# A change to a kernel

A Trainium2 kernel in Tile. Each change is traced through the code before it is run; then its result is given, and at the end why.

## The inputs

From the reference program:

~~~python
D_MODEL = 1024
BATCH = 1
SEQ = 512
DEPTH = 1
DEC_BATCH = 8
DEC_SEQ = 1
PAST_LEN = 2048
PAGE_SIZE = 128
SSM_WIDTH = D_MODEL
SSM_GROUP = 16
SSM_GROUPS = SSM_WIDTH // SSM_GROUP
SSM_STATE = 64
SSM_CHUNK = 128
DT_MIN = 0.001
DT_MAX = 0.1
HEAD_DIM = 64
HEADS_PER_GROUP = 4
DIL_WINDOWS = (128, 512, 2048)
DIL_RATES = (1, 4, 16)
N_DIL_GROUPS = 3
ATTN_HEADS = N_DIL_GROUPS * HEADS_PER_GROUP
ATTN_WIDTH = ATTN_HEADS * HEAD_DIM
SLOT_WIDTH = HEADS_PER_GROUP * HEAD_DIM
Q_BLOCK = 128
ALIBI_MAX_EXP = 8.0
D_FF = 2816
RMS_EPS = 1e-6
IN_WIDTH = SSM_WIDTH + 3 * ATTN_WIDTH + 2 * D_MODEL
kernel_name = "hybrid_s5_dilated_attn_macaron_step"
F32 = jnp.float32
~~~

The reference program's inputs, by name, type and shape:

~~~text
x_prompt: float32 [1, 512, 1024]
x_sample: float32 [8, 1, 1024]
state_ssm_re: float32 [1, 8, 64, 64]
state_ssm_im: float32 [1, 8, 64, 64]
cache_kv_w128: float32 [1, 8, 128, 2, 4, 64]
cache_kv_w512: float32 [1, 8, 512, 2, 4, 64]
cache_kv_w2048: float32 [1, 8, 2048, 2, 4, 64]
ffn1_norm: float32 [1, 1024]
ffn1_w_gate: float32 [1, 1024, 2816]
ffn1_w_up: float32 [1, 1024, 2816]
ffn1_w_down: float32 [1, 2816, 1024]
mix_norm: float32 [1, 1024]
w_in: float32 [1, 1024, 5376]
ssm_lambda_re: float32 [1, 64, 64]
ssm_lambda_im: float32 [1, 64, 64]
ssm_b_re: float32 [1, 64, 64, 16]
ssm_b_im: float32 [1, 64, 64, 16]
ssm_c_re: float32 [1, 64, 16, 64]
ssm_c_im: float32 [1, 64, 16, 64]
ssm_d: float32 [1, 1024]
ssm_log_dt: float32 [1, 64]
w_glu: float32 [1, 1024, 1024]
q_gain: float32 [1, 64]
k_gain: float32 [1, 64]
w_proj_a: float32 [1, 1024, 1024]
w_proj_b: float32 [1, 256, 1024]
w_out: float32 [1, 1024, 1024]
ffn2_norm: float32 [1, 1024]
ffn2_w_gate: float32 [1, 1024, 2816]
ffn2_w_up: float32 [1, 1024, 2816]
ffn2_w_down: float32 [1, 2816, 1024]
~~~

## The kernel

This version passes the check below. Parts that the changes do not touch are left out, as marked.

~~~python
import math
from contextlib import ExitStack
import numpy as np
import concourse.bass as bass
import concourse.tile as tile
from concourse import mybir
from concourse.masks import make_identity
F32 = mybir.dt.float32
F32R = mybir.dt.float32r
I32 = mybir.dt.int32
AF = mybir.ActivationFunctionType
ALU = mybir.AluOpType
AX = mybir.AxisListType
PSUM = bass.MemoryType.PSUM
DRAM = bass.MemoryType.DRAM
D = 1024
DFF = 2816
NT = 520
H = 260
QW = 130
KB = 8
FB = 22
PARTS = ((0, 8), (8, 15), (15, 22))
NP = 32
CW = 144
NC = 136
LENS = (128, 512, 2048)
DILS = (1, 4, 16)
EPS = 1e-6
MAGIC = 12582912.0
WARM = 2
FIRST = (8, 0, 9, 1, 2, 10, 3, 11, 4, 5, 12, 6, 7)
K1 = 5
EARLY = 2
ENTER = 2
RB = 7
SC = 1.85
LV = (21, 22, 22, 24, 25, 25, 26, 26)
NB = (16, 17, 17, 17, 18, 18, 19, 20, 21, 22, 22, 22, 22)
AT = (23, 24, 26, 27, 27, 28, 28, 29, 29, 30, 30, 31, 31, 31, 32, 32, 33, 35, 37)
KS = (22, 23, 23, 24, 26, 26, 27, 28)
SM = (31, 31, 36, 39, 39)
YB = (29, 29, 29, 29, 29, 31, 31, 33)
NL = 12
KV = 8
GA = 3
WIN_ORDER = (8, 9, *range(8), *range(10, 42))
WR, WS, AHEAD = 2, 3, 3
def build(tc, A):
    nc = tc.nc
    V, S, G, T = nc.vector, nc.scalar, nc.gpsimd, nc.tensor
    dma = nc.sync.dma_start
    put = nc.scalar.dma_start
    later = nc.gpsimd.dma_start
    ctx = ExitStack()
    def pool(stack, name, bufs=1, space=None):
        kw = {} if space is None else {"space": space}
        return stack.enter_context(tc.tile_pool(name=name, bufs=bufs, **kw))
    cp = pool(ctx, "cp")
    wp = pool(ctx, "wp")
    xp = pool(ctx, "xp")
    tp = pool(ctx, "tp")
    dp = pool(ctx, "dp", space=DRAM)
    s1p = pool(ctx, "s1p", bufs=2, space=PSUM)
    uD = dp.tile([KB, 128, 4, CW], F32, name="uD")
    xD = dp.tile([KB, 128, NT], F32, name="xD")
    gD = dp.tile([16, 128, NT], F32, name="gD")
    pD = dp.tile([128, NP, 2, 64], F32, name="pD")
    qD = dp.tile([128, NP, 3, 64], F32, name="qD")
    kD = dp.tile([D, 112], F32, name="kD")
    yD = dp.tile([NP, 2, 16, 4, NC], F32, name="yD")
    qkD = dp.tile([8, 1536], F32, name="qkD")
    vD = dp.tile([8, 768], F32, name="vD")
    tD = dp.tile([2, 512, 8], F32, name="tD")
    rD = dp.tile([3, NT], F32, name="rD")
    hD = dp.tile([24, NT], F32, name="hD")
    wD = dp.tile([4, 1024], F32, name="wD")
    snD = dp.tile([8, 12], F32, name="snD")
    pnD = dp.tile([32, 3], F32, name="pnD")
    state = {"big": None}
    def col(name, shape, ap):
        t = cp.tile(shape, F32, name=name)
        dma(t, ap)
        return t
    def cache_moves():
        for g in (2, 1, 0):
            n = (LENS[g] - 1) * 512
            for b in range(8):
                src = A[f"kv{g}"][b].rearrange("w f -> (w f)")[512:]
                dst = A[f"okv{g}"][b].rearrange("w f -> (w f)")[0:n]
                rows = 512 if g == 2 else 128
                w = n // rows
                src = src.rearrange("(a w) -> a w", w=w)
                dst = dst.rearrange("(a w) -> a w", w=w)
                for a in range(0, rows, 128):
                    yield dst[a:a + 128], src[a:a + 128]
    copies = cache_moves()
    def behind(t):
        pace = tp.tile([1, 2], F32, name="pace", tag="pace", bufs=2)
        ins = G.tensor_copy(pace[0:1, 0:1], t[0:1, 0:1])
        return tc.issue_after(ins.ins)
    def move_rows(t):
        mv = next(copies, None)
        if mv is not None:
            with behind(t):
                later(mv[0], mv[1])
    def units():
        for wg, wu, wd in (("wg1", "wu1", "wd1"), ("wg2", "wu2", "wd2")):
            for m0, m1 in PARTS:
                for m in range(m0, m1):
                    yield A[wg][m]
                    yield A[wu][m]
                for m in range(KB):
                    yield A[wd][m, :, m0 * 128:m1 * 128]
            if wg == "wg1":
                for m in WIN_ORDER:
                    yield A["win"][m]
                for m in range(KB):
                    yield A["wglu"][m]
                for m in range(KB):
                    yield A["wpb"][m]
                    yield A["wpa"][m]
                for m in range(KB):
                    yield A["wout"][m]
    class Ring:
        def __init__(self, tiles):
            self.tiles, self.i = tiles, 0
        def next(self):
            t = self.tiles[self.i % len(self.tiles)]
            self.i += 1
            return t
    stream, ahead = units(), []
    raws = Ring([wp.tile([128, 1024], F32, name=f"wr{i}") for i in range(WR)])
    whs = Ring([wp.tile([128, 1024], F32R, name=f"wh{i}") for i in range(WS)])
    wls = Ring([wp.tile([128, 1024], F32R, name=f"wl{i}") for i in range(WS)])
    def wsplit(raw, h, l):
        S.activation(h, raw, AF.Copy)
        V.tensor_tensor(l, raw, h, ALU.subtract)
    def wfetch():
        ap = next(stream, None)
        if ap is None:
            return
        n = ap.shape[1]
        raw = raws.next()
        dma(raw[:, 0:n], ap)
        h, l = whs.next(), wls.next()
        wsplit(raw[:, 0:n], h[:, 0:n], l[:, 0:n])
        ahead.append([(h[:, c:c + 512], l[:, c:c + 512]) for c in range(0, n, 512)])
    def whalf(i, c):
        if c == 0:
            start.append((next(stream), raws.next(), whs.next(), wls.next()))
            ahead.append([])
        ap, *tiles_ = start[i]
        raw, h, l = (t[:, c:c + 512] for t in tiles_)
        dma(raw, ap[:, c:c + 512])
        wsplit(raw, h, l)
        ahead[i].append((h, l))
    start = []
    def wnext():
        while len(ahead) < AHEAD:
            n = len(ahead)
            wfetch()
            if len(ahead) == n:
                break
        return ahead.pop(0)
    def bigs(stack, name, n):
        p = pool(stack, name, space=PSUM)
        return Ring([p.tile([128, 2, 512], F32, name=f"{name}{i}") for i in range(n)])
    def big():
        return state["big"].next()
    def mark(i):
        tc.stamp_issue_order_token(i.ins, "products")
    def mm(ps, w, xs, k0=0, k1=None, cut=H, halves=(0, 1), between=None):
        n = len(xs)
        for k in range(k0, n if k1 is None else k1):
            xh, xl = xs[k]
            wh, wl = w[k // 4]
            c = slice(k % 4 * 128, (k % 4 + 1) * 128)
            for j, (a, b) in enumerate(((wh, xh), (wh, xl), (wl, xh))):
                for hf in halves:
                    x = b[:, cut:NT] if hf else b[:, 0:cut]
                    i = T.matmul(ps[:, hf, 0:x.shape[1]], lhsT=a[:, c], rhs=x,
                                 start=k == 0 and j == 0, stop=k == n - 1 and j == 2)
                    mark(i)
            if between is not None and k % 2:
                next(between, None)
    def two(t):
        return t.rearrange("p (a b) -> p a b", a=2)
    def pv(ps):
        return ps[:, :, 0:H]
    def tmp(tag, bufs=2):
        return tp.tile([128, NT], F32, name="t_" + tag, tag=tag, bufs=bufs)
    def rsqrt(y, v, t, q):
        V.tensor_scalar(t.bitcast(I32), v.bitcast(I32), 1, None, op0=ALU.logical_shift_right)
        V.tensor_scalar(y.bitcast(I32), t.bitcast(I32), -1.0, float(0x5F3759DF), op0=ALU.mult, op1=ALU.add)
        V.tensor_scalar(v, v, -0.5, None, op0=ALU.mult)
        for _ in range(3):
            V.tensor_tensor(q, y, y, ALU.mult)
            V.tensor_tensor(q, q, v, ALU.mult)
            V.scalar_tensor_tensor(y, q, 1.5, y, op0=ALU.add, op1=ALU.mult)
    class Norm:
        def __init__(self, wi):
            self.wi = wi
            self.xs = []
            self.sq = []
        def add(self, x, squares=True):
            m = len(self.xs)
            w = wn[:, self.wi * KB + m:self.wi * KB + m + 1]
            xh = xp.tile([128, NT], F32R, name="xh", tag="xh", bufs=KB)
            xl = xp.tile([128, NT], F32R, name="xl", tag="xl", bufs=KB)
            S.activation(xh, x, AF.Copy, scale=w)
            V.scalar_tensor_tensor(xl, x, w, xh, op0=ALU.mult, op1=ALU.subtract)
            self.xs.append((xh, xl))
            if squares:
                self.add_square(x)
        def add_square(self, x):
            if not self.sq:
                self.acc = tp.tile([128, NT], F32, name="acc", tag="acc", bufs=1)
                S.activation(self.acc, x, AF.Square)
            else:
                sq = tmp("sq")
                S.activation(sq, x, AF.Square)
                V.tensor_tensor(self.acc, self.acc, sq, ALU.add)
            self.sq.append(x)
        def finish(self, mark=lambda i: None, urgent=False):
            self.Q = tp.tile([128, QW], F32, name="Rq", tag="Rq", bufs=1)
            ps = s1p.tile([128, 512], F32, name="s1")
# ... lines 228 to 232 left out
            R = tp.tile([128, NT], F32, name="R", tag="R", bufs=1)
# ... lines 234 to 238 left out
            for hf in range(2):
                ps = s1p.tile([128, 512], F32, name="s1")
# ... lines 241 to 245 left out
    def split(pool_, th, tl, src, bufs, scale=None):
        h = pool_.tile([128, NT], F32R, name=th, tag=th, bufs=bufs)
        l = pool_.tile([128, NT], F32R, name=tl, tag=tl, bufs=bufs)
        if scale is None:
            S.activation(h, src, AF.Copy)
            V.tensor_tensor(l, src, h, ALU.subtract)
        else:
            S.activation(h, src, AF.Copy, scale=scale)
            V.scalar_tensor_tensor(l, src, scale, h, op0=ALU.mult, op1=ALU.subtract)
        return h, l
# ... lines 256 to 300 left out
    ones = cp.tile([128, 32], F32, name="ones")
    V.memset(ones, 1.0)
    ps = s1p.tile([128, 512], F32, name="s1")
# ... lines 304 to 306 left out
    X = [pf.tile([128, NT], F32, name="x", tag="x", bufs=KB) for m in range(KB)]
# ... lines 308 to 314 left out
    ident = cp.tile([128, 128], F32, name="ident")
# ... lines 316 to 330 left out
    def ssm_build():
        t32 = lambda name: sb.tile([128, NP], F32, name=name)
# ... lines 333 to 335 left out
        for g2 in range(2):
            src = A["log_dt"]
            dma(ldt[g2 * 64:(g2 + 1) * 64], bass.AP(tensor=src.tensor, offset=src.offset + g2 * NP, ap=[[0, 64], [1, NP]]))
        bre, bim, cre, cim = (sb.tile([128, NP, 16], F32, name=n) for n in ("bre", "bim", "cre", "cim"))
        for t, n in ((bre, "b_re"), (bim, "b_im"), (cre, "c_re"), (cim, "c_im")):
            dma(t, A[n].rearrange("p (a b) -> p a b", b=16))
        zer = sb.tile([16, 48], F32, name="zer")
        G.memset(zer, 0.0)
        later(kD.rearrange("(a c) f -> c a f", c=16)[:, :, 0:48], zer.unsqueeze(1).broadcast_to([16, 64, 48]))
        dsk = sb.tile([128, KB], F32, name="dsk")
        dma(dsk, A["dskip"])
        eye = sb.tile([128, 16], F32, name="eye")
# ... lines 348 to 350 left out
        def exp(out, x):
            V.tensor_scalar(a, x, -87.0, 88.0, op0=ALU.max, op1=ALU.min)
            V.tensor_scalar(b, a, 1.4426950408889634, MAGIC, op0=ALU.mult, op1=ALU.add)
            V.tensor_scalar(b, b, -MAGIC, None, op0=ALU.add)
            V.scalar_tensor_tensor(a, b, -0.693359375, a, op0=ALU.mult, op1=ALU.add)
            V.scalar_tensor_tensor(a, b, 2.12194440054690583e-4, a, op0=ALU.mult, op1=ALU.add)
            V.tensor_scalar(c, a, 1.0 / 5040, None, op0=ALU.mult)
            for n in (720, 120, 24, 6, 2, 1):
                V.scalar_tensor_tensor(c, c, 1.0 / n, a, op0=ALU.add, op1=ALU.mult)
            V.tensor_scalar(e.bitcast(I32), b, 8388608.0, 127 * 8388608.0, op0=ALU.mult, op1=ALU.add)
            V.scalar_tensor_tensor(out, c, 1.0, e, op0=ALU.add, op1=ALU.mult)
# ... lines 362 to 391 left out
        wq = [sb.tile([128, NP, 5], F32, name=n) for n in ("wqr", "wqi")]
        wr = [wq[0][:, :, t] for t in range(5)]
        wi = [wq[1][:, :, t] for t in range(5)]
        V.memset(wr[0], 1.0)
        V.memset(wi[0], 0.0)
        V.scalar_tensor_tensor(wr[1], e, 1.0, b, op0=ALU.add, op1=ALU.mult)
        V.tensor_tensor(wi[1], c, b, ALU.mult)
        V.tensor_scalar(a, wr[1], -1.0, None, op0=ALU.add)
        V.tensor_tensor(b, lr, lr, ALU.mult)
        V.tensor_tensor(c, lim, lim, ALU.mult)
        V.tensor_tensor(b, b, c, ALU.add)
        V.reciprocal(b, b)
        fr, fi = t32("fr"), t32("fi")
        V.tensor_tensor(c, a, lr, ALU.mult)
        V.tensor_tensor(e, wi[1], lim, ALU.mult)
        V.tensor_tensor(c, c, e, ALU.add)
        V.tensor_tensor(fr, c, b, ALU.mult)
        V.tensor_tensor(c, wi[1], lr, ALU.mult)
        V.tensor_tensor(e, a, lim, ALU.mult)
        V.tensor_tensor(c, c, e, ALU.subtract)
        V.tensor_tensor(fi, c, b, ALU.mult)
        yield
        def cmul(orr, oi, ar, ai, br, bi, t1, t2):
            V.tensor_tensor(t1, ar, br, ALU.mult)
            V.tensor_tensor(t2, ai, bi, ALU.mult)
            V.tensor_tensor(orr, t1, t2, ALU.subtract)
            V.tensor_tensor(t1, ar, bi, ALU.mult)
            V.tensor_tensor(t2, ai, br, ALU.mult)
            V.tensor_tensor(oi, t1, t2, ALU.add)
        cmul(wr[2], wi[2], wr[1], wi[1], wr[1], wi[1], a, b)
        cmul(wr[3], wi[3], wr[2], wi[2], wr[1], wi[1], a, b)
        cmul(wr[4], wi[4], wr[2], wi[2], wr[2], wi[2], a, b)
        xr, xi = wr[4], wi[4]
        for W in (W4, W32):
            V.tensor_copy(W[0][:, 0], xr)
            V.tensor_copy(W[0][:, 1], xr)
            V.tensor_scalar(W[1][:, 0], xi, -1.0, None, op0=ALU.mult)
            V.tensor_copy(W[1][:, 1], xi)
            if W is W4:
                for sq in (t32("w8r"), t32("w8i")), (t32("w16r"), t32("w16i")), (t32("w32r"), t32("w32i")):
                    cmul(*sq, xr, xi, xr, xi, a, b)
                    xr, xi = sq
        V.tensor_copy(A1[:, 0], wr[1])
        V.tensor_copy(A1[:, 1], wi[1])
        yield
        brr, bri = (sb.tile([128, NP, 16], F32, name=n) for n in ("brr", "bri"))
        t1 = sb.tile([128, 640], F32, name="st1")
        t2 = sb.tile([128, 640], F32, name="st2")
        v3 = lambda t: t[:, 0:512].rearrange("p (a b) -> p a b", b=16)
        bc = lambda t: t.unsqueeze(2).broadcast_to([128, NP, 16])
        cmul(brr, bri, bc(fr), bc(fi), bre, bim, v3(t1), v3(t2))
        yield
        pb = [sb.tile([128, 8, 4, 16], F32, name=n) for n in ("pbr", "pbi")]
        qb = [sb.tile([128, 8, 5, 16], F32, name=n) for n in ("qbr", "qbi")]
        bb2 = [sb.tile([128, 8, 2, 16], F32, name=n) for n in ("bpr", "bpi")]
        for t in bb2:
            G.memset(t, 0.0)
        for qt in range(4):
            pr = slice(qt * 8, qt * 8 + 8)
            t1v = t1[:, 0:512].rearrange("p (a s c) -> p a s c", s=4, c=16)
            t2v = t2[:, 0:512].rearrange("p (a s c) -> p a s c", s=4, c=16)
            def wrev(t):
                w = t[:, pr, 0:4]
                r = bass.AP(tensor=w.tensor, offset=w.offset + 3, ap=[list(w.ap[0]), list(w.ap[1]), [-1, 4], [0, 16]])
                return r
            bb = lambda t: t[:, pr].unsqueeze(2).broadcast_to([128, 8, 4, 16])
            for o, (x0, x1), op in ((pb[0], (brr, bri), ALU.subtract), (pb[1], (bri, brr), ALU.add)):
                V.tensor_tensor(t1v, wrev(wq[0]), bb(x0), ALU.mult)
                V.tensor_tensor(t2v, wrev(wq[1]), bb(x1), ALU.mult)
                V.tensor_tensor(o, t1v, t2v, op)
                yield
            for ri in range(2):
                ps = s1p.tile([128, 512], F32, name="s1")
                for j in range(4):
                    T.transpose(ps[:, j * 128:(j + 1) * 128], pb[ri][:, j * 2:j * 2 + 2].rearrange("p a s c -> p (a s c)"), ident)
                st = sb.tile([128, 512], F32, name="pst", bufs=2)
                S.activation(st, ps, AF.Copy)
                for a in range(2):
                    for g2 in range(2):
                        r = slice(g2 * 64, g2 * 64 + 64)
                        put(pD[r, qt * 8 + a:qt * 8 + 8:2, ri], st[a * 64:a * 64 + 64].rearrange("p (a b) -> p a b", b=128)[:, :, r])
                yield
            t1v = t1[:, 0:640].rearrange("p (a s c) -> p a s c", s=5, c=16)
            t2v = t2[:, 0:640].rearrange("p (a s c) -> p a s c", s=5, c=16)
            cb = lambda t: t[:, pr].unsqueeze(2).broadcast_to([128, 8, 5, 16])
            wb = lambda t: t[:, pr].unsqueeze(3).broadcast_to([128, 8, 5, 16])
            for o, (x0, x1), op in ((qb[0], (cre, cim), ALU.subtract), (qb[1], (cim, cre), ALU.add)):
                V.tensor_tensor(t1v, wb(wq[0]), cb(x0), ALU.mult)
                V.tensor_tensor(t2v, wb(wq[1]), cb(x1), ALU.mult)
                if op == ALU.add:
                    V.tensor_scalar(t1[:, 0:640], t1[:, 0:640], -1.0, None, op0=ALU.mult)
                    op = ALU.subtract
                V.tensor_tensor(o, t1v, t2v, op)
                yield
            for ri in range(2):
                dma(qD[:, pr, ri], qb[ri].rearrange("p a s c -> p a (s c)")[:, :, 16:80])
                for g2 in range(2):
                    r = slice(g2 * 64, g2 * 64 + 64)
                    S.activation(bb2[ri][r, :, g2], (brr, bri)[ri][r, pr], AF.Copy)
            for u in range(2):
                ps = s1p.tile([128, 512], F32, name="s1")
                for ri in range(2):
                    for j in range(4):
                        T.matmul(ps[j * 32:j * 32 + 32, 0:64], lhsT=bb2[ri][:, u * 4 + j].rearrange("p h c -> p (h c)"),
                                 rhs=qb[ri][:, u * 4 + j, 0:4].rearrange("p s c -> p (s c)"), start=ri == 0, stop=ri == 1)
                ks = sb.tile([128, 64], F32, name="ks", bufs=2)
                S.activation(ks, ps[:, 0:64], AF.Copy)
                m = qt * 2 + u
                V.scalar_tensor_tensor(ks[:, 0:16], eye, dsk[:, m:m + 1], ks[:, 0:16], op0=ALU.mult, op1=ALU.add)
                dma(kD[m * 128:(m + 1) * 128, 48:112], ks)
            yield
        kv_ = kD.rearrange("(a h c) f -> c a h f", h=2, c=16)
        for g2 in range(2):
            for s in range(4):
                r0 = g2 * 64 + s * 16
                later(qD[r0:r0 + 16, :, 2], kv_[:, :, g2, (3 - s) * 16:(3 - s) * 16 + 64])
        yield
    W4, W32 = ([cp.tile([128, 2, NP], F32, name=f"{n}{i}") for i in range(2)] for n in ("W4", "W32"))
    A1 = cp.tile([128, 2, NP], F32, name="A1")
    building = ssm_build()
    def fill1():
        next(building, None)
    hold = {}
    def last1(m, c, x):
        if m == 0:
            hold["n"] = Norm(1)
        x = X[m]
        dma(xD[m], x)
        hold["n"].add(x)
    ffn(pf, n1.xs, R1, X, last1, fill1, first)
    for _ in building:
        pass
    ffn1.close()
    mid = ExitStack()
    bigB = ExitStack()
    state["big"] = bigs(bigB, "bigB", 2)
    sps = ExitStack()
    sp = pool(sps, "sp", bufs=2, space=PSUM)
    qkp = pool(mid, "qkp")
    atp = pool(mid, "atp")
    n2 = hold["n"]
    R2 = n2.finish(urgent=True)
    sel = atp.tile([128, 46], F32, name="sel")
    dma(sel, A["sel"])
    ss = sp.tile([128, 512], F32, name="sb", tag="sb")
    qk = []
    def qk_block(b, between=None):
        ps = big()
        mm(ps, wnext(), n2.xs, between=between)
        t = qkp.tile([128, NT], F32, name="qk", tag="qk", bufs=12)
        S.activation(two(t), pv(ps), AF.Copy)
        qk.append(t)
        sq = tmp("sq")
        S.activation(sq, t, AF.Square)
        for q in range(4):
            T.matmul(ss[q * 32:q * 32 + 24, 0:QW], lhsT=sel[:, 22 - 2 * b:46 - 2 * b], rhs=sq[:, q * QW:(q + 1) * QW],
                     start=b == 0, stop=b == 11)
    qk_block(0)
    qk_block(1)
    ssm = ExitStack()
    smp = pool(ssm, "smp")
    NH = NP // 2
    XS = [smp.tile([128, 2, NH, 145], F32, name=f"XS{h}") for h in range(2)]
    x0 = tmp("G")[:, 0:NP * 16].rearrange("p (r x) -> p r x", r=2)
    for ri, n in enumerate(("x0_re", "x0_im")):
        dma(x0[:, ri], A[n])
    for h in range(2):
        S.activation(XS[h][:, :, :, 0:8], x0.rearrange("p r (a b) -> p r a b", b=8)[:, :, h * NH:(h + 1) * NH], AF.Copy)
        V.memset(XS[h][:, :, :, 8:9], 0.0)
    def uload(u):
        t = smp.tile([128, 4, CW], F32, name="ut", tag="ut", bufs=2)
        later(t, uD[u])
        return t
    mts = Ring([smp.tile([128, 12, 128], F32, name=f"mt{i}") for i in range(3)])
    for t in mts.tiles:
        G.memset(t[0:64, :, 64:128], 0.0)
        G.memset(t[64:128, :, 0:64], 0.0)
    def mload(ap, u, q):
        n = ap.shape[2]
        t = mts.next()
        for g2 in range(2):
            r = slice(g2 * 64, g2 * 64 + 64)
            q(t[r, 0:4 * n, r], ap[r, u * 4:u * 4 + 4].rearrange("p a n c -> p (a n) c"))
        return t
    def bank():
        return s1p.tile([128, 512], F32, name="s1")[:, 0:3 * NC].rearrange("p (a b) -> p a b", b=NC)
    def entry():
        for u in range(NP // 4):
            ut, mp = uload(u), mload(pD, u, dma)
            for a in range(4):
                p = u * 4 + a
                ps = bank()
                for ri in range(2):
                    mark(T.matmul(ps[:, ri], lhsT=mp[:, a * 2 + ri], rhs=ut[:, a, 8:CW], start=True, stop=True))
                S.activation(XS[p // NH][:, :, p % NH, 9:145], ps[:, 0:2], AF.Copy)
                yield
    entering = entry()
    def scan(h):
        X, pr = XS[h], slice(h * NH, (h + 1) * NH)
        sums = smp.tile([128, 2, NH, 16], F32, name="sums", tag="sums", bufs=2)
        def swap(x):
            return bass.AP(tensor=x.tensor, offset=x.offset + x.ap[1][0],
                           ap=[list(x.ap[0]), [-x.ap[1][0], 2]] + [list(d) for d in x.ap[2:]])
        def advance(out, W, x, add):
            n = 1 if len(x.shape) == 3 else x.shape[3]
            t1, t2 = (tmp(t)[:, 0:2 * NH * n] for t in "ST")
            w = [c[:, :, pr] for c in W]
            if n == 1:
                t1, t2 = (t.rearrange("p (r a) -> p r a", r=2) for t in (t1, t2))
            else:
                w = [c.unsqueeze(3).broadcast_to([128, 2, NH, n]) for c in w]
                t1, t2 = (t.rearrange("p (r a b) -> p r a b", r=2, b=n) for t in (t1, t2))
            V.tensor_tensor(t1, w[0], x, ALU.mult)
            V.tensor_tensor(t2, w[1], swap(x), ALU.mult)
            V.tensor_tensor(t1, t1, t2, ALU.add)
            V.tensor_tensor(out, add, t1, ALU.add)
        def at(j):
            return X[:, :, :, 8 + j:8 + j + 121:8]
        for j in range(1, 8):
            advance(sums, W4, sums if j > 1 else at(1), at(1 + j))
            yield
        for b in range(16):
            advance(X[:, :, :, 16 + 8 * b], W32, X[:, :, :, 8 + 8 * b], sums[:, :, :, b])
            if b % 2:
                yield
        for j in range(7):
            advance(at(j + 1), W4, at(j), at(j + 1))
            yield
        x0 = [X[:, ri, :, 0:8] for ri in range(2)]
        xn = [X[:, ri, :, 137:145] for ri in range(2)]
        t = tmp("S")[:, 0:8 * NH].rearrange("p (a b) -> p a b", b=8)
        ab = lambda ri: A1[:, ri, pr].unsqueeze(2).broadcast_to([128, NH, 8])
        for o, a, b, op in ((0, 0, 0, ALU.add), (0, 1, 1, ALU.subtract), (1, 0, 1, ALU.add), (1, 1, 0, ALU.add)):
            V.tensor_tensor(t, ab(a), x0[b], ALU.mult)
            V.tensor_tensor(xn[o], xn[o], t, op)
        o = tmp("G")[:, 0:18 * NH].rearrange("p (r a b) -> p r a b", r=2, b=9)
        S.activation(o, X[:, :, :, 136:145], AF.Copy)
        for ri in range(2):
            later(A["ostate"][ri][:, pr], o[:, ri])
        yield
    def scans():
        lo, hi = scan(0), scan(1)
        for order in ((lo,) * 7, (lo, hi) * 8, (lo, hi) * 7 + (hi,), (lo,), (hi,) * 8):
            for x in order:
                next(x, None)
                yield
    scanning = scans()
    paced = {"n": 0, "s": 0}
    side = []
    def pace(n=1):
        paced["n"] += n
        while paced["s"] < paced["n"] * SC:
            next(scanning, None)
            paced["s"] += 1
        for at, it in side:
            while at and at[0] <= paced["n"]:
                at.pop(0)
                next(it)
    def leave():
        for u in range(NP // 4):
            mt, ut, ps = mload(qD, u, later), uload(u), big()
            X, p0 = XS[u * 4 // NH], u * 4 % NH
            for a in range(4):
                p = p0 + a
                out = ps[:, a // 2, a % 2 * NC:(a % 2 + 1) * NC]
                mark(T.matmul(out, lhsT=mt[:, a * 3], rhs=X[:, 0, p, 0:NC], start=True, stop=False))
                mark(T.matmul(out, lhsT=mt[:, a * 3 + 1], rhs=X[:, 1, p, 0:NC], start=False, stop=False))
                mark(T.matmul(out, lhsT=mt[:, a * 3 + 2], rhs=ut[:, a, 0:NC], start=False, stop=True))
            S.activation(X[:, 0, p0:p0 + 4, 0:NC].rearrange("p (x a) b -> p x a b", x=2),
                         ps[:, :, 0:2 * NC].rearrange("p x (a b) -> p x a b", b=NC), AF.Copy)
            if u % 2 == 1:
                p = u * 4 - 4
                for g2 in range(2):
                    for t in range(4):
                        r0 = g2 * 64 + t * 16
                        dma(yD[p:p + 8, g2, :, t].rearrange("a k j -> k a j"), X[r0:r0 + 16, 0, p0 - 4:p0 + 4, 0:NC])
            yield
    leaving = leave()
    side.append((list(LV), leaving))
    us = Ring([atp.tile([128, 576], F32, name="us", tag="p", bufs=2).rearrange("p (s t) -> p s t", t=CW) for _ in range(2)])
    for t in us.tiles:
        G.memset(t, 0.0)
    for m in range(KB):
        ps = big()
        mm(ps, wnext(), n2.xs, between=entering if m > ENTER else None)
        u = us.next()
        for hf, c0, c1 in ((0, 0, 256), (0, 256, 260), (1, 260, 384), (1, 384, 512)):
            o = u[:, c0 // 128:(c1 + 127) // 128, 8 + c0 % 128:8 + (c1 - 1) % 128 + 1]
            src = ps[:, hf, c0 - hf * H:c1 - hf * H]
            r = R2[:, c0:c1]
            if c1 - c0 > 128:
                src, r = (x.rearrange("p (a b) -> p a b", b=128) for x in (src, r))
            else:
                o = o[:, 0]
            V.tensor_tensor(o, src, r, ALU.mult)
        for o in (u[:, 0, 0:8], u[:, 3, NC:CW]):
            V.tensor_tensor(o, ps[:, 1, 512 - H:520 - H], R2[:, 512:520], ALU.mult)
        for s in range(4):
            o = uD[m]
            dma(bass.AP(tensor=o.tensor, offset=o.offset + s * 16 * 4 * CW, ap=[[64 * 4 * CW, 2], [CW, 64], [1, CW]]), u[:, s])
        if m > 5:
            pace()
    Rt = atp.tile([128, 8], F32, name="Rt")
    def columns():
        for r in range(4):
            later(Rt[r * 32:r * 32 + 32, 0:4], rD[1, r * 128:r * 128 + 128].rearrange("(i a) -> a i", a=32))
        later(Rt[:, 4:8], rD[1, 0:512].rearrange("(r n) -> n r", r=4))
    for b in range(2, 12):
        qk_block(b, entering)
        if b == RB:
            with behind(qk[b]):
                columns()
        pace()
    nq = atp.tile([128, 576], F32, name="nq", tag="p", bufs=2)
    rv, rt, rq, rs = (nq[:, i * QW:(i + 1) * QW] for i in range(4))
    V.memset(rv, 1.0)
    for q in range(4):
        r = slice(q * 32, q * 32 + 24)
        V.scalar_tensor_tensor(rv[r], ss[r, 0:QW], 1.0 / 64, n2.Q[r], op0=ALU.mult, op1=ALU.mult)
    V.tensor_tensor(rv, rv, n2.Q, ALU.mult)
    V.tensor_scalar(rv, rv, EPS, None, op0=ALU.add)
    rsqrt(rs, rv, rt, rq)
    V.tensor_tensor(rs, rs, n2.Q, ALU.mult)
    for q in range(4):
        dma(hD[:, q * QW:(q + 1) * QW], rs[q * 32:q * 32 + 24])
    def tiles(t):
        return t.rearrange("p (i r a) -> p r i a", r=4, a=32)
    def mixed(t, r):
        return t.rearrange("p (r i a) -> p r i a", r=r, a=32)
    OB = atp.tile([128, 2, 2, 512], F32, name="OB")
    room = OB.rearrange("p a l t -> p (a l t)")
    hole = {"t": room[:, 0:NT]}
    norms = [room[:, (1 + i) * NT:(2 + i) * NT] for i in range(2)]
    last = [room[:, 3 * NT:3 * NT + 96], room[:, 3 * NT + 96:3 * NT + 144]]
    def spread(b):
        for x in range(2):
            dma(norms[b % 2][x * 64:x * 64 + 64], hD[2 * b + x:2 * b + x + 1].broadcast_to([64, NT]))
    def normalise(b):
        t, o, n, gain = qk[b], qk[b], norms[b % 2], gains[:, b // 6:b // 6 + 1]
        def scaled(x, y, z):
            V.scalar_tensor_tensor(x, y, gain, z, op0=ALU.mult, op1=ALU.mult)
        if b % 6 > 1:
            scaled(o[:, 0:512], n[:, 0:512], t[:, 0:512])
        else:
            o, hole["t"] = hole["t"], t
            qk[b] = o
            if b < 6:
                y, z = (x[:, 0:512].rearrange("p (r n) -> p r n", r=4) for x in (n, t))
                scaled(o[:, 0:512].rearrange("p (n r) -> p r n", r=4), y, z)
            else:
                for r in range(4):
                    scaled(tiles(o[:, 0:512])[:, r], *(mixed(x[:, 0:512], 4)[:, r] for x in (n, t)))
        scaled(last[0][:, b::12], n[:, 512:NT], t[:, 512:NT])
        if b < 10:
            spread(b + 2)
        if b >= 6:
            later(A["okT"][b - 6], qk[b][:, 0:512])
    def gate(i):
        ps = big()
        mm(ps, wnext(), n2.xs)
        t = tmp("sq")
        S.activation(two(t), pv(ps), AF.Copy)
        put(gD[i], t)
    def tokens(x):
        n = 96 - 48 * x
        pt = s1p.tile([128, 512], F32, name="s1")
        T.transpose(pt[0:n, 0:128], last[x], ident)
        o = atp.tile([128, 576], F32, name="tok", tag="p", bufs=2)[0:n, 0:128]
        S.activation(o, pt[0:n, 0:128], AF.Copy)
        later((qkD, vD)[x].rearrange("s (b f) -> (s b) f", f=128), o)
        for g in range(3):
            later(A[f"okv{g}"][:, LENS[g] - 1, x * 256:(x + 1) * 256], sampled[1 + x][:, g * 256:(g + 1) * 256])
    sampled = qkD[:, 0:768], qkD[:, 768:1536], vD
    def normal():
        for b in range(2):
            spread(b)
        for b in range(12):
            normalise(b)
            if b == 7:
                S.activation(hole["t"][:, 0:512], qk[0][:, 0:512], AF.Copy)
                qk[0] = hole["t"]
            yield
        tokens(0)
        yield
    side.append((list(NB), normal()))
    vt = atp.tile([128, 4, 768], F32, name="vt")
    for b in range(6):
        ps = big()
        mm(ps, wnext(), n2.xs, cut=256 if b < 2 else H)
        v = tmp("sq")
        if b < 2:
            for hf in range(2):
                S.activation(tiles(v[:, 0:512])[:, hf * 2:hf * 2 + 2], mixed(ps[:, hf, 0:256], 2), AF.Copy)
            S.activation(v[:, 512:520], ps[:, 1, 256:264], AF.Copy)
        else:
            S.activation(two(v), pv(ps), AF.Copy)
        pt = s1p.tile([128, 512], F32, name="s1")
        for r in range(4):
            T.transpose(pt[:, r * 128:(r + 1) * 128], v[:, r * 128:(r + 1) * 128], ident)
        for r in range(4):
            x = r if b < 2 else r + 4
            S.activation(vt[:, r, b * 128:(b + 1) * 128], pt[:, r * 128:(r + 1) * 128], AF.Copy, scale=Rt[:, x:x + 1])
        V.tensor_tensor(last[1][:, b::6], v[:, 512:520], R2[:, 512:520], ALU.mult)
        if b == 5:
            tokens(1)
        pace()
    later(A["ovt"].rearrange("r p f -> p r f"), vt)
    dist = atp.tile([128, 512], F32, name="dist")
    dma(dist, A["dist"])
    own, oth = (atp.tile([128, 2, 16, 2], F32, name=n) for n in ("own", "oth"))
    ob = []
    def attention(r):
        qc = slice(r * 128, (r + 1) * 128)
        lo = 0 if r else 128
        for hp in range(2):
            pair = [sp.tile([128, 512], F32, name="sb", tag="sb") for _ in range(2)]
            for g in range(3):
                for h2 in range(2):
                    pr = slice(h2 * 64, h2 * 64 + 64)
                    q, k = qk[g * 2 + hp], qk[6 + g * 2 + hp]
                    if g == 0:
                        o, kc = pair[h2][:, lo:256], slice(r * 128 - 128 + lo, r * 128 + 128)
                    else:
                        o, kc = pair[h2][:, 128 + g * 128:256 + g * 128], qc
                    T.matmul(o, lhsT=q[pr, qc], rhs=k[pr, kc], start=True, stop=True)
            pTs = []
            for h2 in range(2):
                h = hp * 2 + h2
                slope = -(2.0 ** (-8.0 * (h + 1) / 12))
                p = atp.tile([128, 576], F32, name="p", tag="p", bufs=2)[:, 0:512]
                V.scalar_tensor_tensor(p[:, lo:512], dist[:, lo:512], slope, pair[h2][:, lo:512], op0=ALU.mult, op1=ALU.add)
                st = own[:, :, r * 4 + h]
                if lo:
                    for l in range(2):
                        V.tensor_reduce(st[:, l, 0:1], p[:, (256 if l else lo):256 + l * 256], AX.X, ALU.max, negate=True)
                else:
                    V.tensor_reduce(st[:, :, 0], p.rearrange("p (l k) -> p l k", l=2), AX.X, ALU.max, negate=True)
                for l in range(2):
                    x = p[:, (256 if l else lo):256 + l * 256]
                    S.activation(x, x, AF.Exp, bias=st[:, l, 0:1], accum_out=st[:, l, 1:2])
                j0 = lo // 128
                pT = atp.tile([128, 4, 128], F32, name="pT", tag="pT", bufs=2)
                pt = s1p.tile([128, 512], F32, name="s1")
                for j in range(j0, 4):
                    T.transpose(pt[:, j * 128:(j + 1) * 128], p[:, j * 128:(j + 1) * 128], ident)
                S.activation(pT[:, j0:4], pt[:, lo:512].rearrange("p (a b) -> p a b", b=128), AF.Copy)
                pTs.append(pT)
                if h2:
                    po = s1p.tile([128, 512], F32, name="s1")
                    for j in range(j0, 4):
                        l, kt = j // 2, r if j > 1 else r - 1 + j
                        for x in range(2):
                            c = (j - 1 if l else 0) * 256 + (hp * 2 + x) * 64
                            T.matmul(po[x * 64:x * 64 + 64, l * 128:l * 128 + 128], lhsT=vt[:, kt, c:c + 64], rhs=pTs[x][:, j],
                                     start=j in (j0, 2), stop=j % 2 == 1)
                    S.activation(OB[:, hp, :, qc], po[:, 0:256].rearrange("p (l q) -> p l q", l=2), AF.Copy)
                yield
    def exchange():
        def nat(x):
            return x.rearrange("(r n) x -> n r x", r=4)
        def mix(x):
            return x.rearrange("(n r) x -> n r x", r=4)
        for l, v in ((0, nat), (1, mix)):
            later(v(tD[l]), own[:, l].rearrange("p (r h) x -> p r (h x)", r=4))
        for l, v in ((0, nat), (1, mix)):
            later(oth[:, l].rearrange("p (r h) x -> p r (h x)", r=4), v(tD[1 - l]))
    def combine():
        w = atp.tile([128, 3, 2, 16], F32, name="w")
        V.tensor_tensor(w[:, 0], own[:, :, :, 0], oth[:, :, :, 0], ALU.min)
        V.tensor_tensor(w[:, 1], w[:, 0], own[:, :, :, 0], ALU.subtract)
        V.tensor_tensor(w[:, 2], w[:, 0], oth[:, :, :, 0], ALU.subtract)
        S.activation(w[:, 1:3], w[:, 1:3], AF.Exp)
        V.tensor_tensor(w[:, 0], w[:, 1], own[:, :, :, 1], ALU.mult)
        V.tensor_tensor(w[:, 2], w[:, 2], oth[:, :, :, 1], ALU.mult)
        V.tensor_tensor(w[:, 0], w[:, 0], w[:, 2], ALU.add)
        V.reciprocal(w[:, 0], w[:, 0])
        x = w[:, 2].rearrange("p l r -> p (l r)")
        V.tensor_tensor(x.rearrange("p (h a) -> p a h", h=4), *(w[:, i].rearrange("p l (r h) -> p (l r) h", h=4) for i in (1, 0)), ALU.mult)
        pt = s1p.tile([128, 512], F32, name="s1")
        T.transpose(pt[0:32, 0:128], x, ident)
        wt = atp.tile([128, 576], F32, name="wt", tag="p", bufs=2)[0:32, 0:128]
        S.activation(wt, pt[0:32, 0:128], AF.Copy)
        later(wD.rearrange("h (a n) -> (h a) n", n=128), wt)
        W = vt.rearrange("p r f -> p (r f)")[:, 0:2048].rearrange("p (a f) -> p a f", a=2)
        for h in range(4):
            later(W[h % 2 * 64:h % 2 * 64 + 64, h // 2], wD[h:h + 1].broadcast_to([64, 1024]))
        yield
        for hp in range(2):
            t = atp.tile([128, 576], F32, name="ob", tag="p", bufs=2)[:, 0:NT]
# ... lines 881 to 886 left out
    def all_attention():
        for r in range(4):
            yield from attention(r)
        exchange()
        yield
        yield from combine()
    attending = all_attention()
    ys = []
    def y_block(m):
        y = tmp("G")
        src = yD[m * 4:m * 4 + 4].rearrange("a g k t j -> (a g k) t j")
        later(y[:, 0:512].rearrange("p (t j) -> p t j", t=4), src[:, :, 8:NC])
        later(y[:, 512:520], src[:, 0, 0:8])
        q = tmp("T")
        S.activation(q, y, AF.Square)
        V.tensor_scalar(q, q, 0.044715, 1.0, op0=ALU.mult, op1=ALU.add)
        V.tensor_tensor(q, q, y, ALU.mult)
        S.activation(q, q, AF.Tanh, scale=math.sqrt(2.0 / math.pi))
        V.scalar_tensor_tensor(y, q, 1.0, y, op0=ALU.add, op1=ALU.mult)
        ys.append(split(yp, "yh", "yl", y, KB, scale=0.5))
    spare = mts.tiles.pop().rearrange("p a b -> p (a b)")
    sc = atp.tile([128, 3, 8, 4], F32, name="sc")
    def heads(t):
        return t.rearrange("p (g h d) -> p g h d", g=3, h=4)
    def cached(t, b, kv):
        for g in range(3):
            n = LENS[g] // DILS[g]
            src = A[f"kv{g}"][b].rearrange("(n d) f -> n d f", d=DILS[g])[:, 0, kv * 256:(kv + 1) * 256]
            dma(t[:, g * 256:(g + 1) * 256], src)
    def scores():
        for b in range(8):
            kt, qb = spare[:, 0:768], spare[:, 768:1536]
            cached(kt, b, 0)
            dma(qb, sampled[0][b:b + 1].broadcast_to([128, 768]))
            V.tensor_tensor(qb, qb, kt, ALU.mult)
            V.tensor_reduce(sc[:, :, b, :], heads(qb), AX.X, ALU.add)
            yield
    def samples():
        pk = sap.tile([128, 3, 32], F32, name="pk")
        sbias = sap.tile([32, 384], F32, name="sbias")
        dma(sbias, A["sbias"])
        s8 = sap.tile([8, 12], F32, name="s8")
        q8, k8, v8 = (sap.tile([128, 768], F32, name="kvt", tag="kvt", bufs=KV)[0:8] for _ in range(3))
        for i, t in enumerate((q8, k8, v8)):
            later(t, sampled[i])
        L = sap.tile([32, 388], F32, name="L")
        st = sap.tile([32, 4], F32, name="sst")
        V.tensor_tensor(q8, q8, k8, ALU.mult)
        V.tensor_reduce(s8.rearrange("p (h g) -> p g h", g=3), heads(q8), AX.X, ALU.add)
        later(snD, s8)
        later(L[:, 384:387], snD.rearrange("b (h g) -> (b h) g", g=3))
        ahead_v = []
        def value():
            b = len(ahead_v)
            if b < 8:
                ahead_v.append(sap.tile([128, 768], F32, name="kvt", tag="kvt", bufs=KV))
                cached(ahead_v[b], b, 1)
# ... lines 944 to 946 left out
        pt = s1p.tile([128, 512], F32, name="s1")
# ... lines 948 to 953 left out
        V.tensor_scalar(L[:, 0:387], L[:, 0:387], st[:, 2:3], None, op0=ALU.mult)
        later(pnD, L[:, 384:387])
        pt = s1p.tile([128, 512], F32, name="s1")
        for g in range(3):
            T.transpose(pt[:, g * 32:(g + 1) * 32], L[:, g * 128:(g + 1) * 128], ident[0:32, 0:32])
        V.tensor_copy(pk, pt[:, 0:96].rearrange("p (a b) -> p a b", b=32))
        pn = sap.tile([8, 12], F32, name="pn")
        later(pn, pnD.rearrange("(b h) g -> b (h g)", h=4))
        yield
        V.tensor_tensor(heads(v8), heads(v8), pn.rearrange("p (h g) -> p g h", g=3).unsqueeze(3).broadcast_to([8, 3, 4, 64]), ALU.mult)
        o8 = sap.tile([8, 256], F32, name="o8")
        V.tensor_tensor(o8, v8[:, 0:256], v8[:, 256:512], ALU.add)
        V.tensor_tensor(o8, o8, v8[:, 512:768], ALU.add)
        oS = sap.tile([128, 768], F32, name="kvt", tag="kvt", bufs=KV)
        for x in range(2):
            po = sp.tile([128, 512], F32, name="sb", tag="sb")
# ... lines 970 to 977 left out
        own8 = sap.tile([128, 2, 8], F32, name="own8")
        pt = s1p.tile([128, 512], F32, name="s1")
# ... lines 980 to 982 left out
        pt = s1p.tile([128, 512], F32, name="s1")
# ... lines 984 to 991 left out
    def outputs():
        while len(ys) < KB:
            y_block(len(ys))
            yield
# ... lines 996 to 1029 left out
    def gated(m):
        g = []
        for i in (m, 8 + m):
            t = obp.tile([128, NT], F32, name="gt", tag="gt", bufs=2 * GA)
            dma(t, gD[i])
            V.tensor_tensor(t, t, R2, ALU.mult)
            S.activation(t, t, AF.Sigmoid)
            g.append(t)
        gates.append(g)
# ... lines 1039 to 1065 left out
    X = []
    for m in range(KB):
        x = pf.tile([128, NT], F32, name="x", tag="x", bufs=KB)
# ... lines 1069 to 1071 left out
    def last2(m, c, x):
        dma(two(A["oyT"][m])[:, c], x)
# ... lines 1074 to 1077 left out
def token_order():
    c = np.arange(512)
    return 4 * (c % 128) + c // 128
def tile_order():
    c = np.arange(128)
    return 4 * (c % 32) + c // 32
def u_order():
    return np.arange(D).reshape(KB, 4, 2, 16).transpose(0, 2, 3, 1).reshape(D)
# ... lines 1086 to 1107 left out
def wlay(w):
    k, m = w.shape
    return np.ascontiguousarray(w.reshape(k // 128, 128, m // 128, 128).transpose(2, 1, 0, 3)).reshape(m // 128, 128, k)
# ... lines 1111 to 1136 left out
OUTS = {
# ... lines 1138 to 1155 left out
def kernel(**inputs):
    import concourse.bacc as bacc
    from concourse.bass_utils import run_bass_kernel_spmd
    arrays = prep(inputs)
    nc = bacc.Bacc("TRN2", target_bir_lowering=False, num_devices=1)
    aps = {n: nc.dram_tensor("in_" + n, a.shape, mybir.dt.from_np(a.dtype), kind="ExternalInput").ap() for n, a in arrays.items()}
    for n, s in OUTS.items():
        aps[n] = nc.dram_tensor("out_" + n, s, F32, kind="ExternalOutput").ap()
    with tile.TileContext(nc, schedule_with_timeline_sim=True) as tc:
        build(tc, aps)
    r = run_bass_kernel_spmd(nc, [{"in_" + n: a for n, a in arrays.items()}], core_ids=[0])
    return post({n: r.results[0]["out_" + n] for n in OUTS})
~~~

## The check

Each version is built for the chip and then run in the instruction-level simulator with its race detector on. The run must end, and the outputs must be finite and agree with the reference within bounds. A version can fail by a data race, a semaphore race, a deadlock, NaN or inf, wrong values, a read of memory that it has not written, or a refusal by the build. The simulator fills memory that was never written with NaN and refuses most reads of bytes that still belong to an earlier tile. Tile gives a tile its slot at its first write; tiles of one tag take their slots in the order in which the code first writes them, while other ready work may be reordered; a deadlock over slots is found when the kernel is built.

## Change 1, to the kernel above

~~~diff
--- before.py
+++ after.py
@@ -32,10 +32,10 @@
 FIRST = (8, 0, 9, 1, 2, 10, 3, 11, 4, 5, 12, 6, 7)
 K1 = 5
 EARLY = 2
-ENTER = 2
+ENTER = 3
 RB = 7
 SC = 1.85
-LV = (21, 22, 22, 24, 25, 25, 26, 26)
+LV = (22, 22, 23, 24, 26, 26, 27, 27)
 NB = (16, 17, 17, 17, 18, 18, 19, 20, 21, 22, 22, 22, 22)
 AT = (23, 24, 26, 27, 27, 28, 28, 29, 29, 30, 30, 31, 31, 31, 32, 32, 33, 35, 37)
 KS = (22, 23, 23, 24, 26, 26, 27, 28)
@@ -577,7 +577,7 @@
         return s1p.tile([128, 512], F32, name="s1")[:, 0:3 * NC].rearrange("p (a b) -> p a b", b=NC)
     def entry():
         for u in range(NP // 4):
-            ut, mp = uload(u), mload(pD, u, dma)
+            ut, mp = uload(u), mload(pD, u, put)
             for a in range(4):
                 p = u * 4 + a
                 ps = bank()
@@ -640,7 +640,7 @@
     side = []
     def pace(n=1):
         paced["n"] += n
-        while paced["s"] < paced["n"] * SC:
+        while paced["s"] < (paced["n"] - 1) * SC:
             next(scanning, None)
             paced["s"] += 1
         for at, it in side:
@@ -688,7 +688,7 @@
             V.tensor_tensor(o, ps[:, 1, 512 - H:520 - H], R2[:, 512:520], ALU.mult)
         for s in range(4):
             o = uD[m]
-            dma(bass.AP(tensor=o.tensor, offset=o.offset + s * 16 * 4 * CW, ap=[[64 * 4 * CW, 2], [CW, 64], [1, CW]]), u[:, s])
+            later(bass.AP(tensor=o.tensor, offset=o.offset + s * 16 * 4 * CW, ap=[[64 * 4 * CW, 2], [CW, 64], [1, CW]]), u[:, s])
         if m > 5:
             pace()
     Rt = atp.tile([128, 8], F32, name="Rt")
~~~

### Trace

1. The diff, hunk by hunk.
 - `ENTER` goes 2 to 3, moving the first block that advances `entering`. `LV` changes, moving the pace counts at which `leaving` advances.
 - `mload(pD, u, put)` moves the `mt` ring loads from the sync queue to the ScalarE queue.
 - `(paced["n"] - 1) * SC` delays every scan step by one pace.
 - The four writes of `uD[m]` from `u[:, s]` go from `dma` to `later`, the GpSimd queue.
 - No shape, tag, pool size or PSUM tile changes.

2. Does `entry` read a `uD[u]` that the code has not yet written? `mm` calls `next(between, None)` at k = 1, 3, 5, 7, so four calls a block. With `m > ENTER` the blocks are m = 4..7. Calls 1-4 (m=4) cover u=0, and `uload(0)` reads `uD[0]`, written at m=0. Block m=5 covers u=1 and m=7 covers u=3, written at m=3. Then `qk_block(2)` to `qk_block(5)` cover u=4..7, after all eight writes. Calls total 16 + 40 = 56 against 32 yields, so the generator finishes in b=5.

3. Does `scan(0)` start before its half of `XS` is filled? It needs p = 0..15, that is 16 calls. At m=6 only 12 have run; n=1, and the bound is (1-1)*1.85 = 0, so no step runs. At m=7 there are 16 calls and n=2; the bound 1.85 gives two steps. The new `- 1` is what holds this: with the old bound two steps would have run at m=6.

4. Does `scan(1)` start too early? `(lo,) * 7, (lo, hi) * 8` makes the first `hi` the ninth step. At b=4, n=5, the bound is 7.4, so eight steps. At b=5, n=6, the bound is 9.25, so ten. Call 32, which fills p=31, happens inside `mm` of b=5, before that pace. XS[1] is complete.

5. `leave` overwrites `X[:, 0, p0:p0 + 4, 0:NC]`, columns 0..135, which `scan` still reads through `x0` (columns 0:8). The last useful `lo` step is 7 + 16 + 15 + 1 = 39. `LV[0]` is 22: the bound is 21*1.85 = 38.85, so 39 steps, and the scan loop in `pace` runs before the `side` loop. For u=4, `LV[4]` is 26: the bound is 25*1.85 = 46.25, giving 47 steps. The 23 yields of `hi` end at step 46. A start at 25 would have seen only 45 steps; 26 does not. The middle entry u=3 at 24 belongs to XS[0], already finished.

6. Do consumers of `yD` come too soon? Writes follow odd u: u=1 at 22, u=3 at 24, u=5 at 26, u=7 at 27. The first `YB` entry, a lower bound on the pace for `y_block`, is 29. `spare = mts.tiles.pop()` comes after the v loop, at n = 2 + 10 + 6 = 18; entry ended at n=6 and leave begins at 22, so leave rotates over the remaining two tiles, as their count says.

7. The moved writes: is `uD` ordered when writer and reader share the GpSimd queue? The Trainium skill's DMA page says a shared queue does not order a read after a write; a completion semaphore does. `uD` is a `dp` tile and the AP keeps `o.tensor`, so the dependency is recorded and the wait generated. The reuse of `us` after two blocks is guarded likewise. Destination [2, 64, 144] and source [128, 144] hold 18432 elements each, fp32 on both sides with no cast; DRAM and SBUF are both reachable from GpSimd.

8. `put` on ScalarE: can it close a cycle? The load for u waits for matmuls of u-3, whose banks were drained by earlier `S.activation` calls in code order. Nothing it waits for is later in the code, and GpSimd's `uload` waits on older matmuls only. The `pD` read waits on the older `put` writes to the same DRAM tile. The target is SBUF, with no transpose. The zero halves set by `G.memset` are untouched because the load writes `t[r, 0:4 * n, r]`.

9. Tags: `tmp("S")`, `"T"`, `"G"` are taken in code order by short-lived steps. The final `o` of `lo` is at n=22 and of `hi` at 26, both before the first `YB` entry, 29. `nq` of tag `p` waits for `us` readers, now on GpSimd; those writes come earlier in the code than `columns()`, so no wait points forward.

10. The close of `ssm`, and the opening of `yp` and `sap`, lie in omitted lines. Whether the close follows n=27 cannot be read; the `YB` value 29 is compatible with it.

11. Weighing: the delays move together, each bound meeting its dependency exactly. The riskiest access is `leave` at u=4 overwriting `X` columns; `LV[4]` = 26 with 47 steps closes it. A pass is forecast, with the unseen pool close as the residue.

Verdict before the run: it passes the check (chance of passing: 85 in 100).

### Result

The version passed the check. It also gave the right result on a Trainium2 chip.

## Why change 1 passed

A near version read memory that it had not written, or went out of bounds:

~~~text
RuntimeError: Attempt to read data for sbuf tensor XS0_4642 (id: 283) accessed memory that's potentially conflicting with
  - bri_1331 (line 437, 
~~~

From that version to this one:

~~~diff
--- before.py
+++ after.py
@@ -36,5 +36,5 @@
 RB = 7
 SC = 1.85
-LV = (21, 22, 22, 24, 25, 25, 26, 26)
+LV = (22, 22, 23, 24, 26, 26, 27, 27)
 NB = (16, 17, 17, 17, 18, 18, 19, 20, 21, 22, 22, 22, 22)
 AT = (23, 24, 26, 27, 27, 28, 28, 29, 29, 30, 30, 31, 31, 31, 32, 32, 33, 35, 37)
@@ -641,5 +641,5 @@
     def pace(n=1):
         paced["n"] += n
-        while paced["s"] < paced["n"] * SC:
+        while paced["s"] < (paced["n"] - 1) * SC:
             next(scanning, None)
             paced["s"] += 1
~~~

The deciding place is the first scan step. `advance(sums, W4, ... at(1), at(1 + j))` reads columns of all sixteen pairs of `XS[0]`, and `entry` fills one pair per `next(between, None)`, four per block.

With `ENTER = 3` the blocks m=4, 5, 6 make twelve calls, so p=12..15 are unfilled at the first `pace()`. `while paced["s"] < (paced["n"] - 1) * SC` gives a bound of 0 there. At m=7 there are sixteen calls and the bound 1.85 lets two steps run.

The near version had `paced["n"] * SC`: two steps at m=6, with four pairs missing. Its message names a read of `XS0` over bytes of `bri`, an earlier tile; the reading instruction is not named, and likely is the first multiply in `advance`. The old bound would also have let a ninth step, the first `hi`, run at n=5 with only 28 of 32 pairs filled (not run).

The later start needs the shifted `LV`: at 22 the bound 38.85 gives 39 steps, the last `lo`; at 26 the bound 46.25 gives 47, past the last working `hi` at 46. The deciding rule comes from the code and the message: a generator must not read pairs that no earlier traced instruction has written.

The trace in hindsight. The forecast was right. Step 3 decided it, and the near version's message, a read of `XS0` before it was filled, agrees with its sentence about two steps at m=6. The counts in steps 2 to 5 recount correctly: 16 + 40 calls, 39 steps at 22, 45 at 25, 47 at 26.

Step 11 is false in "each bound meeting its dependency exactly": at 26 there are 47 steps where 46 are needed, one spare. Its "riskiest access" is the `leave` overwrite; the fault shown by a run is the early read of `XS[0]`. Step 8 is too narrow in "waits on older matmuls only": `later(t, uD[u])` also waits for the writes of `uD[u]`, as step 7 says; those are older too, so its conclusion stands.

Steps 6 and 9 take 29 for `y_block` from `YB`, whose use is in left-out lines. Step 10 left the pool close open; the pass settles that for this build, and the chip run gave the right result.

To carry over. When a producing generator is started a block later, recount its calls against every consumer's first trip that reads the whole tile, shift the consumer's pace to match, and recount the later overwrites against the consumer's last step.
